# A change to a kernel

A Trainium2 kernel in Tile. Each change is traced through the code before it is run; then its result is given, and at the end why.

## The inputs

From the reference program:

~~~python
D_MODEL = 1024
BATCH = 1
SEQ = 1024
DEPTH = 1
CHUNK = 64
N_META = 16
Q_BLOCK = 128
N_PAD = Q_BLOCK - N_META
PREFIX = N_PAD + N_META
MIX_WIDTH = D_MODEL
RET_HEADS = 4
RET_DV = (MIX_WIDTH // 2) // RET_HEADS
RET_DK = RET_DV // 2
FOX_HEADS = 8
FOX_DH = (MIX_WIDTH // 2) // FOX_HEADS
D_FF = 2816
CONV_W = 3
ROPE_BASE = 10000.0
EPS = 1e-6
NEG = -1e30
RET_QK = RET_HEADS * RET_DK
RET_V = RET_HEADS * RET_DV
FOX_W = FOX_HEADS * FOX_DH
SPLIT_POINTS = (RET_QK, 2 * RET_QK, 2 * RET_QK + RET_V, 2 * RET_QK + 2 * RET_V,
                2 * RET_QK + 2 * RET_V + FOX_W, 2 * RET_QK + 2 * RET_V + 2 * FOX_W,
                2 * RET_QK + 2 * RET_V + 3 * FOX_W)
IN_WIDTH = 2 * RET_QK + 2 * RET_V + 3 * FOX_W + FOX_HEADS
kernel_name = "hymba_retention_fox_convffn_block"
_drawn_inputs = setup_inputs
def setup_inputs(seed: int = 0) -> dict:
    key = jax.random.key(seed)
    ks = jax.random.split(key, 13)
    f32 = jnp.float32
    return {
        "x": jax.random.normal(ks[0], (BATCH, SEQ, D_MODEL), f32),
        "meta_tokens": jax.random.normal(ks[1], (N_META, D_MODEL), f32),
        "attn_norm_g": 1.0 + 0.02 * jax.random.normal(ks[2], (DEPTH, D_MODEL), f32),
        "w_in": jax.random.normal(ks[3], (DEPTH, D_MODEL, IN_WIDTH), f32) * D_MODEL ** -0.5,
        "fox_forget_b": jax.random.uniform(ks[4], (DEPTH, FOX_HEADS), f32, 1.0, 5.0),
        "ret_norm_g": 1.0 + 0.02 * jax.random.normal(ks[5], (DEPTH, RET_V), f32),
        "w_out": jax.random.normal(ks[6], (DEPTH, MIX_WIDTH, D_MODEL), f32) * MIX_WIDTH ** -0.5,
        "ffn_norm_g": 1.0 + 0.02 * jax.random.normal(ks[7], (DEPTH, D_MODEL), f32),
        "w_up": jax.random.normal(ks[8], (DEPTH, D_MODEL, 2 * D_FF), f32) * D_MODEL ** -0.5,
        "conv_w": jax.random.normal(ks[9], (DEPTH, CONV_W, D_FF), f32) * CONV_W ** -0.5,
        "conv_b": 0.02 * jax.random.normal(ks[10], (DEPTH, D_FF), f32),
        "w_down": jax.random.normal(ks[11], (DEPTH, D_FF, D_MODEL), f32) * D_FF ** -0.5,
        "final_norm_g": 1.0 + 0.02 * jax.random.normal(ks[12], (D_MODEL,), f32),
    }
def setup_inputs(seed=0):
    import zlib
    import numpy as np
    out = dict(_drawn_inputs(seed))
    spreads = {}
    factors = {'attn_norm_g': 2.919,
     'ret_norm_g': 6.514,
     'ffn_norm_g': 4.136,
     'conv_b': 6.086,
     'final_norm_g': 2.891}
    for name, (base, spread) in spreads.items():
        noise = np.random.default_rng([zlib.crc32(name.encode()), seed]).standard_normal(out[name].shape)
        drawn = base * np.exp(spread * noise) if base else spread * noise
        out[name] = __import__('jax').numpy.asarray(drawn.astype(out[name].dtype))
    for name, factor in factors.items():
        out[name] = (out[name] * factor).astype(out[name].dtype)
    return out
~~~

## The kernel

This version passes the check below. Parts that the changes do not touch are left out, as marked.

~~~python
from contextlib import ExitStack, nullcontext
import numpy as np
import concourse.bass as bass
import concourse.tile as tile
from concourse import mybir
from concourse.bass import bass_isa
from concourse._compat import with_exitstack
F32 = mybir.dt.float32
F32R = mybir.dt.float32r
AF = mybir.ActivationFunctionType
ALU = mybir.AluOpType
PSUM = bass.MemoryType.PSUM
DRAM = bass.MemoryType.DRAM
P = 128
NM = 16
NF = 1024
NT = NM + NF
Q0 = 14
NQ = NT - Q0
KT = 8
NH_R = 4
NH_F = 8
NFT = 22
EPS = 1e-6
NEG = -1e30
CH_T = [(0, 346), (346, 348), (694, 346)]
CH_Q = [(0, 342), (342, 342), (684, 342)]
TT = [(0, NM)] + [(NM + P * j, P) for j in range(8)]
KTILES = [(P * j, min(P, NT - P * j)) for j in range(9)]
S_AG, S_FG, S_LG, S_RG = 0, 8, 16, 24
S_CW, S_CB, S_FB, S_END = 28, 94, 116, 124
FX = {}
# ... lines 33 to 41 left out
CHUNKS = [(14, 242), (256, 256), (512, 256), (768, 272)]
CW = 272
XG = [0, NM + 256, NM+512, NM+768, NT]
# ... lines 45 to 51 left out
RV = 3
LW = [[max(0, q + n - max(q, P * j)) for j in range(9) if P * j < q + n] for q, n in CHUNKS]
GRP = 2
NATIVE = (2, 3)
NA = 6
NB_ = 0
RB = 2
AHEAD = 1
ND = CHUNKS[3][0] - Q0
GP = 3
WARM = 9
WAB = 2
W0P = 3
NM_ = 2
SCALE = [[], [], [0, 1], [4, 5]]
SC6 = 1
SCP = 0
FIN = 1
RP = [1, 1]
FCH = [(0, 512), (512, 256), (768, 256)]
SUME = [255, 0, 0]
OUTE = [127, 8, 66]
@with_exitstack
def tile_hymba_block(ctx, tc, xt, wrv0, wrv1, wft, wout, wup, wdn, small, cst, rope, dtab, out):
    nc = tc.nc
    act, dve, pool, pe, sp = nc.scalar, nc.vector, nc.gpsimd, nc.tensor, nc.sync
    def f(t):
        return t.bitcast(F32)
    def mk(es, name, bufs=1, **kw):
# ... lines 81 to 99 stand in the diff
    rT = cp.tile([9, P], F32, name="rT")
    rT2 = cp.tile([9, P], F32, name="rT2")
    def split(hi, lo, src, eng_lo):
        act.copy(hi, src)
        eng_lo.tensor_tensor(lo, src, f(hi), op=ALU.subtract)
    def rstd(d, n, src, scale, pl):
        pc, fc = (104, 10) if n == NT else (114, 9)
        ps = bank(pl)
        for c in range(fc):
            pe.matmul(ps[:pc, c:c + 1], lhsT=src[:, c::fc], rhs=ones, start=True, stop=True)
        r = cp.tile([P, 10], F32, tag="rst", name="rst", bufs=2)
        act.activation(r[:pc, :fc], ps[:pc, :fc], AF.Sqrt, bias=epsc[:pc], scale=scale)
        dve.reciprocal(r[:pc, :fc], r[:pc, :fc])
        sp.dma_start(d.rearrange("o (p c) -> (o p) c", c=fc), r[:pc, :fc])
    sp_ = mk(ctx, "st", 2)
    wa = ExitStack()
    xp = mk(wa, "xp")
    xh = xp.tile([P, KT, NT], F32R, name="xh")
# ... lines 118 to 123 stand in the diff
        off = FX[name]
        hs, ls = [], []
        for half in range(2):
# ... lines 127 to 134 stand in the diff
        return hs, ls
    def proj_t(unit, chunks, t0):
        hs, ls = unit
        pss = [bank(pj) for _ in chunks]
        for k in range(KT):
            w_h, w_l = hs[k // 4][:, k % 4, :], ls[k // 4][:, k % 4, :]
            for i, (w_, x_) in enumerate(((w_h, xh), (w_h, xl), (w_l, xh))):
                for ps, (a, n) in zip(pss, chunks):
                    pe.matmul(ps[:, :n], lhsT=w_, rhs=x_[:, k, t0 + a:t0 + a + n],
                              start=(k == 0 and i == 0), stop=(k == KT - 1 and i == 2))
        return pss
    def proj_n(wt, k, ps, t0, c0, w):
        w_h, w_l = wt[k]
        x_h, x_l = xh[:, k, t0:t0 + P], xl[:, k, t0:t0 + P]
        pe.matmul(ps[:, :w], lhsT=x_h, rhs=w_h[:, c0:c0 + w], start=(k == 0), stop=False)
        pe.matmul(ps[:, :w], lhsT=x_h, rhs=w_l[:, c0:c0 + w], start=False, stop=False)
        pe.matmul(ps[:, :w], lhsT=x_l, rhs=w_h[:, c0:c0 + w], start=False, stop=(k == KT - 1))
    def load_rv(p, wr, pool_, k):
        w = RVW[p]
        raw = pool_.tile([P, 520], F32, tag="raw", name="rv_raw", bufs=RV)
# ... lines 155 to 159 left out
    def forget_gates(bb, z):
# ... lines 161 to 164 left out
        act.activation(t1, t1, AF.Exp, scale=-1.0)
# ... lines 166 to 169 left out
        dve.tensor_tensor(t2, t2, t4, op=ALU.add)
        dve.tensor_tensor(t3, t3, t4, op=ALU.add)
        dve.reciprocal(t3, t3)
        dve.tensor_tensor(t1, t1, t3, op=ALU.mult)
        dve.tensor_tensor(t1, t1, t2, op=ALU.mult)
        dve.tensor_scalar(t2, zf, 0.0, None, op0=ALU.min)
        dve.tensor_tensor(t2, t2, t1, op=ALU.subtract)
        tri = bb.tile([P, 2 * P], F32, tag="tri", name="tri")
        sp.dma_start(tri, cst[:, P:3 * P])
        ps = bank(pq)
        pe.matmul(ps[:, :n], lhsT=tri[:, :P], rhs=t2, start=True, stop=True)
        pe.matmul(ps[:, n:2 * n], lhsT=tri[:, P:], rhs=t2, start=True, stop=True)
        cs = bb.tile([P, n], F32, tag="fg3", name="cs")
        cp_ = bb.tile([P, n], F32, tag="fg1", name="cp")
        dve.tensor_scalar(cs, ps[:, :n], -1.0, None, op0=ALU.mult)
        dve.tensor_copy(cp_, ps[:, n:2 * n])
        for j in range(1, 8):
# ... lines 187 to 197 stand in the diff
        dts = []
        for s in range(2):
            dt = bk.tile([P, 514], F32, tag="dt", name="dt", bufs=2)
            sp.dma_start(dt, dtab[2 * p + s])
            dts.append(dt)
        rss = [bb.tile([P, P], F32, tag="rs", name="rs", bufs=2) for _ in range(2)]
        r2s = [None, None]
        if p == 0:
            z = bk.tile([P, 9, NH_F], F32, tag="z", name="z")
            pool.memset(z, 200.0)
        ev = [0]
        for b in range(4):
            T0 = NM + 256 * b
            js = ([0] if b == 0 else []) + [2 * b + 1, 2 * b + 2]
            g0, g1 = TT[js[0]][0], T0 + 256
            qs = Q0 if b == 0 else T0
            nq_ = g1 - qs
            nqs, nks, vns = {}, {}, {}
            rj = rts[max(i for i in range(len(rts)) if XT[i] <= js[-1])]
            for j in js:
                t0, r = TT[j]
# ... lines 219 to 250 left out
            for nm in ("ka", "qa", "ql", "kb", "qb"):
                ops[nm] = bk.tile([P, CW], F32R, tag=nm, name=nm, bufs=2)
                def src(j, r):
# ... lines 254 to 257 left out
                for j in js:
                    t0, r = TT[j]
# ... lines 260 to 265 left out
            for j in js:
                t0, r = TT[j]
# ... lines 268 to 273 left out
                vn = bk.tile([P, 2, 2, P], F32R, tag="vn", name="vn", bufs=5)
# ... lines 275 to 280 left out
            for s in range(2):
                h = 2 * p + s
                k2, q2, ql = ops["ka" if s == 0 else "kb"], ops["qa" if s == 0 else "qb"], ops["ql"]
                hs_ = slice(0, 64) if s == 0 else slice(64, P)
                ls_ = slice(64, P) if s == 0 else slice(0, 64)
                shs, sls = [], []
                for (j, q_) in keys:
                    t0, r = TT[j]
# ... lines 289 to 301 left out
                po = bank(pv)
# ... lines 303 to 308 left out
                for i, (j, q_) in enumerate(keys):
                    r = TT[j][1]
                    n = g1 - q_
                    o_ = po[:, q_ - qs:nq_]
# ... lines 313 to 317 left out
                if b < 3:
# ... lines 319 to 324 left out
                    R = rss[s]
                    tmp = bb.tile([P, P], F32, tag="rtmp", name="rtmp", bufs=1)
# ... lines 327 to 340 left out
        def fin():
            for s in range(2):
                h = 2 * p + s
                sq = bb.tile([P, NQ], F32, tag="rsq", name="rsq")
                act.activation(sq, ots[s], AF.Square)
                if RP[p]:
                    rs_ = bb.tile([P, NQ], F32, tag="rss", name="rss")
                    pool.partition_all_reduce(rs_, sq, P, bass_isa.ReduceOp.add)
                    sp.dma_start(ro_d[h], rs_[0:1, :])
                    r = cp.tile([P, 10], F32, tag="rst", name="rst", bufs=2)
                    ro2 = ro_d[h].rearrange("o (p c) -> (o p) c", c=9)
                    sp.dma_start(r[:114, :9], ro2)
                    act.activation(r[:114, :9], r[:114, :9], AF.Sqrt, bias=epsc[:114], scale=1.0 / P)
                    dve.reciprocal(r[:114, :9], r[:114, :9])
                    sp.dma_start(ro2, r[:114, :9])
                else:
                    rstd(ro_d[h], NQ, sq, 1.0 / P, pv)
                if p == 1:
                    sp.dma_start(mix_d[h], ots[s])
# ... lines 360 to 367 stand in the diff
    sp.dma_start(sm, small)
    pool.memset(ones, 1.0)
    pool.memset(epsc, EPS)
    warm = cp.tile([P, 1], F32, name="warm")
    act.activation(warm, ones, AF.Sqrt)
    xs_ = ExitStack()
    xsp = mk(xs_, "xsp", 3)
    acc = stage("acc")
    XW = max(b - a for a, b in zip(XG, XG[1:]))
    lx = []
    wt0 = []
    zt = xsp.tile([P, 640], F32R, name="zt")
    pool.memset(f(zt), 0.0)
    for _ in range(WARM):
        pe.matmul(bank(pv), lhsT=zt[:, 0:P], rhs=zt[:, P:], start=True, stop=True)
    pool.memset(rT2, 0.0)
    pool.memset(r9, 0.0)
    ps_first = ([bank(pj) for _ in range(3)], [bank(pq) for _ in range(3)])
    def load_x(k, gi):
        c0, c1 = XG[gi], XG[gi + 1]
# ... lines 388 to 397 left out
        else:
            sq = xsp.tile([P, XW], F32, tag="sqx", name="sq", bufs=2)[:, :n]
# ... lines 400 to 406 left out
    def rt_cols(tiles, dst, c0):
        ps = bank(pv)
        for i, (t0, r) in enumerate(tiles):
# ... lines 410 to 413 left out
        for m, i, e in parts:
            r_ = dst[:m, c0 + i:c0 + e]
# ... lines 416 to 431 left out
    ro_d = [dr.tile([1, NQ], F32, name=f"ro{h}") for h in range(4)]
    def norms():
# ... lines 434 to 436 left out
        ps = bank(pv)
# ... lines 438 to 441 left out
        sp.dma_start(rb, rb_d.to_broadcast([P, NT]))
        sp.dma_start(rT2[0:8, :], rb_d[:, 0:NF].rearrange("o (j p) -> (o j) p", p=P))
        sp.dma_start(rT2[8:9, 0:NM], rb_d[:, NF:])
    def norms_k():
        ps = bank(pv)
        pe.transpose(ps[:, :9], rT2, idf[:9, :9])
        act.copy(rtk, ps[:, :9])
    xs_.close()
    bb = mk(ra, "bb")
    fin, ots = retention(0, wt0, ps_first)
    mixg_d = [dr.tile([P, NQ], F32, name=f"mixg{h}") for h in range(7)]
    def gate(h, gt, o, late=False):
        for ps, (a, n) in zip(proj_t(load_ft(f"rg{h}", (dve, pool)[GL[h]], lx[-1] if h == 0 else None), CH_Q, Q0), CH_Q):
            dve.tensor_tensor(gt[:, a:a + n], ps[:, :n], rb[:, Q0 + a:Q0 + a + n], op=ALU.mult)
        act.activation(gt, gt, AF.Silu)
        if late:
            sp.dma_start(o, ro_d[h].to_broadcast([P, NQ]))
            dve.tensor_tensor(gt, gt, o, op=ALU.mult)
# ... lines 460 to 748 stand in the diff
        act.activation(hss[d][:, 0, :], H[d], AF.Copy, scale=g)
        dve.scalar_tensor_tensor(hss[d][:, 1, :], H[d], g, f(hss[d])[:, 0, :], op0=ALU.mult, op1=ALU.subtract)
# ... lines 751 to 762 stand in the diff
    def up(ft):
        hs, ls = [], []
        for half in range(2):
            raw = wu.tile([P, 1024], F32, tag="raw", name="u_raw", bufs=1)
            sp.dma_start(raw, wup[ft, :, half * 1024:(half + 1) * 1024])
            h = wu.tile([P, 4, 2, P], F32R, tag="uh", name="u_hi")
            l = wu.tile([P, 4, 2, P], F32R, tag="ul", name="u_lo")
            split(h.rearrange("p a b c -> p (a b c)"), l.rearrange("p a b c -> p (a b c)"), raw, pool)
            hs.append(h)
            ls.append(l)
        def mm(ab, pss, chunks, t0):
            for k in range(KT):
                wh_, wl_ = hs[k // 4][:, k % 4, ab, :], ls[k // 4][:, k % 4, ab, :]
                for i, (w_, hl) in enumerate(((wh_, 0), (wh_, 1), (wl_, 0))):
                    for ps, (a, n) in zip(pss, chunks):
                        pe.matmul(ps[:, :n], lhsT=w_, rhs=hss[k][:, hl, t0 + a:t0 + a + n],
                                  start=(k == 0 and i == 0), stop=(k == KT - 1 and i == 2))
        pa = [bank(pj) for _ in CH_Q]
        mm(0, pa, CH_Q, 0)
        at = fw.tile([P, NQ], F32, tag="at", name="at")
        for ps, (a, n) in zip(pa, CH_Q):
# ... lines 784 to 789 left out
        act.activation(ca, ca, AF.Silu, bias=sm[:, S_CB + ft:S_CB + ft + 1])
# ... lines 791 to 794 left out
        for ps, (a, n) in zip(pb, chb):
# ... lines 796 to 802 left out
        wh = fw.tile([P, 1024], F32R, tag="dh", name="d_hi", bufs=2)
        wl = fw.tile([P, 1024], F32R, tag="dl", name="d_lo", bufs=2)
        split(wh, wl, wraw, pool)
        return u, wh, wl
    def down(sts, c0, n, d):
        ps = bank(pq)
        for i, (u, wh, wl) in enumerate(sts):
            w_h, w_l = wh[:, d * P:(d + 1) * P], wl[:, d * P:(d + 1) * P]
# ... lines 811 to 815 left out
    prev = []
# ... lines 817 to 825 left out
    on = es.tile([P, P], F32, name="on", bufs=1)
# ... lines 827 to 846 left out
    for ci, (c0, n) in enumerate(FCH):
# ... lines 848 to 857 left out
        ps = bank(pj)
# ... lines 859 to 864 left out
        pr = bank(pv)[:, :n]
# ... lines 866 to 870 left out
        if ci in (0, len(FCH) - 1):
# ... lines 872 to 888 left out
        row = np.concatenate([cw.reshape(NT, 128), sw.reshape(NT, 256)], 1)
        for j, (t0, r) in enumerate(TT):
# ... lines 891 to 897 left out
        same = (k // 64) == (q // 64)
# ... lines 899 to 910 left out
    xt = tr(np.concatenate([a["meta_tokens"], a["x"][0]], 0).T)
# ... lines 912 to 916 left out
    base = {"rg": 1024, "fq": 1536, "fk": 2048, "fv": 2560}
    wft = np.concatenate([pk(c(base[n[:2]] + 128 * int(n[2]), 128)) for n in FX], 1)
    wo = a["w_out"][0].reshape(8, P, 8, P).transpose(2, 1, 0, 3).reshape(8, P, 1024)
    wu = a["w_up"][0].reshape(8, P, 2, NFT, P).transpose(3, 1, 0, 2, 4).reshape(NFT, P, 2048)
# ... lines 921 to 941 left out
~~~

## The check

Each version is built for the chip and then run in the instruction-level simulator with its race detector on. The run must end, and the outputs must be finite and agree with the reference within bounds. A version can fail by a data race, a semaphore race, a deadlock, NaN or inf, wrong values, a read of memory that it has not written, or a refusal by the build. The simulator fills memory that was never written with NaN and refuses most reads of bytes that still belong to an earlier tile. Tile gives a tile its slot at its first write; tiles of one tag take their slots in the order in which the code first writes them, while other ready work may be reordered; a deadlock over slots is found when the kernel is built.

## Change 1, to the kernel above

~~~diff
--- before.py
+++ after.py
@@ -81,19 +81,21 @@
         return es.enter_context(tc.tile_pool(name=name, bufs=bufs, reuse_waits="tile", **kw))
     cp = mk(ctx, "const")
     dr = ctx.enter_context(tc.tile_pool(name="dram", bufs=1, space=DRAM))
-    pj = mk(ctx, "psj", 3, space=PSUM)
-    pq = mk(ctx, "psq", 3, space=PSUM)
-    pv = mk(ctx, "psv", 2, space=PSUM)
+    eps_ = ExitStack()
+    pj = mk(eps_, "psj", 3, space=PSUM)
+    pq = mk(eps_, "psq", 3, space=PSUM)
+    pv = mk(eps_, "psv", 2, space=PSUM)
+    names = {id(pj): "psj", id(pq): "psq", id(pv): "psv"}
     mix_d = [dr.tile([P, NQ], F32, name=f"mix{k}") for k in range(KT)]
     def bank(pl):
-        n = {id(pj): "psj", id(pq): "psq", id(pv): "psv"}[id(pl)]
+        n = names[id(pl)]
         return pl.tile([P, 512], F32, tag=n, name=n)
     sm = cp.tile([P, S_END], F32, name="sm")
     idf = cp.tile([P, P], F32, name="idf")
     idr = cp.tile([P, P], F32R, name="idr")
     ones = cp.tile([P, 1], F32, name="ones")
     epsc = cp.tile([P, 1], F32, name="epsc")
-    nck = cp.tile([P, 9, NH_F], F32, name="nck")
+    c_d = dr.tile([9, NH_F * P], F32, name="c_d")
     rts = [cp.tile([P, 9], F32, name=f"rts{i}") for i in range(len(XG) - 1)]
     rtk = cp.tile([P, 9], F32, name="rtk")
     r9 = cp.tile([P, 9], F32, name="r9")
@@ -118,6 +120,8 @@
     xl = xp.tile([P, KT, NT], F32R, name="xl")
     rb = xp.tile([P, NT], F32, name="rb")
     wf = mk(wa, "wf", 2)
+    wge = ExitStack()
+    wg = mk(wge, "wg", 2)
     def stage(nm, dt=F32):
         return sp_.tile([P, NT], dt, tag="st", name=nm)
     def load_ft(name, eng_lo, after=None):
@@ -127,8 +131,8 @@
             raw = wf.tile([P, 520], F32, tag="raw", name="f_raw", bufs=RB)[:, :512]
             with tc.issue_after(after.ins) if after is not None else nullcontext():
                 sp.dma_start(raw, wft[:, off + half * 512:off + (half + 1) * 512])
-            h = wf.tile([P, 4, P], F32R, tag="fh", name="f_hi")
-            l = wf.tile([P, 4, P], F32R, tag="fl", name="f_lo")
+            h = wg.tile([P, 4, P], F32R, tag="fh", name="f_hi")
+            l = wg.tile([P, 4, P], F32R, tag="fl", name="f_lo")
             split(h, l, raw.rearrange("p (a b) -> p a b", b=P), eng_lo)
             hs.append(h)
             ls.append(l)
@@ -187,11 +191,11 @@
             c = slice(NH_F * j, NH_F * (j + 1))
             dve.tensor_tensor(cp_[:, c], cp_[:, c], cp_[:, NH_F * (j - 1):NH_F * j], op=ALU.add)
         dve.tensor_tensor(cs[:, NH_F:], cs[:, NH_F:], cp_[:, :n - NH_F], op=ALU.subtract)
-        cd = dr.tile([NT, NH_F], F32, name="c_d")
-        sp.dma_start(cd[0:NM, :], cs[0:NM, 0:NH_F])
-        sp.dma_start(cd[NM:, :].rearrange("(j p) h -> p j h", p=P), cs[:, NH_F:].rearrange("p (j h) -> p j h", h=NH_F))
-        sp.dma_start(nck[:, 0:8, :], cd[0:NF, :].rearrange("(j p) h -> p j h", p=P))
-        sp.dma_start(nck[0:NM, 8, :], cd[NF:, :])
+        pst = bank(pq)
+        pe.transpose(pst[:n, :P], cs, idf)
+        ct = bb.tile([P, 2 * P], F32, tag="tri", name="ct")[:n, :P]
+        act.copy(ct, pst[:n, :P])
+        sp.dma_start(c_d.rearrange("j (h p) -> (j h) p", p=P), ct)
     def retention(p, wt, ps_first):
         rw = RVW[p] - 256
         ots = [gp.tile([P, NQ], F32, tag="g", name="ot") for _ in range(2)]
@@ -360,8 +364,8 @@
             if p == 0:
                 forget_gates(bb, z)
         return fin, ots
-    fa, fv, fe = ExitStack(), ExitStack(), ExitStack()
-    gp = mk(fa, "gp", 2, side="right")
+    eg = ExitStack()
+    gp = mk(eg, "gp", 2, side="right")
     ra = ExitStack()
     wr = mk(ra, "wr")
     bk = mk(ra, "bk")
@@ -460,289 +464,352 @@
             sp.dma_start(o, mix_d[h])
         dve.scalar_tensor_tensor(gt, gt, sm[:, S_RG + h:S_RG + h + 1], o, op0=ALU.mult, op1=ALU.mult)
         sp.dma_start(mixg_d[h] if late else mix_d[h], gt)
-    def scale_rows(k, eng):
-        raw, rc = [gp.tile([P, NQ], F32, tag="g", name=n) for n in ("sraw", "src")]
+    def scale_rows(k):
+        raw, rc = stage("sraw")[:, :NQ], stage("src")[:, :NQ]
         sp.dma_start(raw, mix_d[k])
-        if k < 4:
-            sp.dma_start(rc, ro_d[k].to_broadcast([P, NQ]))
-        else:
-            for s in range(2):
-                sp.dma_start(rc[64 * s:64 * s + 64], ri_d[k - 4][s:s + 1, :].to_broadcast([64, NQ]))
-        eng.tensor_tensor(raw, raw, rc, op=ALU.mult)
+        sp.dma_start(rc, ro_d[k].to_broadcast([P, NQ]))
+        dve.tensor_tensor(raw, raw, rc, op=ALU.mult)
         sp.dma_start(mixg_d[k], raw)
-    if FIN == 0:
-        fin()
     gate(0, stage("gate")[:, :NQ], ots[0])
-    if FIN == 1:
-        fin()
+    fin()
     wt1 = [load_rv(1, wr, bb, k) for k in range(KT)]
     gate(1, stage("gate")[:, :NQ], ots[1])
-    if FIN == 2:
-        fin()
     norms_k()
     retention(1, wt1, None)[0]()
+    for k in range(2):
+        scale_rows(k)
+    for h in (2, 3):
+        gt, o = [gp.tile([P, NQ], F32, tag="g", name=n) for n in ("gate", "aux")]
+        gate(h, gt, o, True)
     ra.close()
-    fpp = [mk(fe, "fpe"), mk(fa, "fpo", side="right")]
-    fp = mk(fa, "fp", 2, side="right")
-    rs_d = [dr.tile([2, NQ], F32, name=f"rs{p}") for p in range(4)]
-    ri_d = [dr.tile([2, NQ], F32, name=f"ri{p}") for p in range(4)]
+    wge.close()
+    eg.close()
+    eps_.close()
+    ef = ExitStack()
+    pS, pT, pO, pj = (mk(ef, n, 2, space=PSUM) for n in ("psS", "psT", "psO", "psD"))
+    names.update({id(pS): "psS", id(pT): "psT", id(pO): "psO", id(pj): "psD"})
+    fa = ExitStack()
+    fp = mk(fa, "fp", 1, side="right")
+    wg = mk(wa, "wx", 4)
     NS = 1152
-    lo_i = [0]
-    def fox_pair(p, vp):
-        fx = fpp[p % 2]
-        qa = fx.tile([P, NT], F32R, tag="fqa", name="fqa")
-        qb = fx.tile([P, NT], F32R, tag="fqb", name="fqb")
-        ql = fx.tile([P, NT], F32R, tag="fql", name="fql")
-        st = stage("qst")
-        for ps, (a, n) in zip(proj_t(load_ft(f"fq{p}", dve), CH_Q, Q0), CH_Q):
-            dve.scalar_tensor_tensor(st[:, Q0 + a:Q0 + a + n], ps[:, :n], 0.125, rb[:, Q0 + a:Q0 + a + n],
-                                     op0=ALU.mult, op1=ALU.mult)
-        qr = slice(Q0, NT)
-        act.copy(qa[0:64, qr], st[0:64, qr])
-        act.copy(qb[64:P, qr], st[64:P, qr])
-        dve.tensor_tensor(ql[0:64, qr], st[0:64, qr], f(qa)[0:64, qr], op=ALU.subtract)
-        dve.tensor_tensor(ql[64:P, qr], st[64:P, qr], f(qb)[64:P, qr], op=ALU.subtract)
-        sp.dma_start(f(qa)[64:P, qr], f(qa)[0:64, qr])
-        sp.dma_start(f(qb)[0:64, qr], f(qb)[64:P, qr])
-        ka = fx.tile([P, NS], F32R, tag="fka", name="fka")
-        kb = fx.tile([P, NS], F32R, tag="fkb", name="fkb")
-        pool.memset(f(ka)[:, NT:], 0.0)
-        pool.memset(f(kb)[:, NT:], 0.0)
-        kst = stage("kst")
-        for ps, (a, n) in zip(proj_t(load_ft(f"fk{p}", dve), CH_T, 0), CH_T):
-            c = slice(a, a + n)
-            dve.tensor_tensor(kst[:, c], ps[:, :n], rb[:, c], op=ALU.mult)
-            act.copy(ka[0:64, c], kst[0:64, c])
-            act.copy(kb[64:P, c], kst[64:P, c])
-            dve.tensor_tensor(ka[64:P, c], kst[0:64, c], f(ka)[0:64, c], op=ALU.subtract)
-            dve.tensor_tensor(kb[0:64, c], kst[64:P, c], f(kb)[64:P, c], op=ALU.subtract)
-        vst = stage("vst")
-        for ps, (a, n) in zip(proj_t(load_ft(f"fv{p}", dve), CH_T, 0), CH_T):
-            act.copy(vst[:, a:a + n], ps[:, :n])
-        while todo:
-            todo.pop(0)()
-        vts = []
-        for g0 in (0, 4, 8):
-            js = list(range(g0, min(9, g0 + 4)))
-            ps = bank(pv)
-            for j in js:
-                k0, r = KTILES[j]
-                pe.transpose(ps[:r, (j - g0) * P:(j - g0 + 1) * P], vst[:, k0:k0 + r], idf)
-            for j in js:
-                r = KTILES[j][1]
-                if p in NATIVE:
-                    vt = vp.tile([P, 3, 64], F32, tag="vt", name="vn", bufs=13)
-                    pool.memset(vt[:, 1, :], 1.0)
-                    act.activation(vt[:r, 0:3:2, :], ps[:r, (j - g0) * P:(j - g0 + 1) * P].rearrange("p (b c) -> p b c", c=64),
-                                   AF.Copy, scale=rtk[:r, j:j + 1])
-                    vts.append(vt)
-                    continue
-                vt = vp.tile([P, 6, 64], F32R, tag="vt", name="vt", bufs=13)
-                pool.memset(f(vt)[:, 1, :], 1.0)
-                pool.memset(f(vt)[:, 4, :], 0.0)
-                v4 = ps[:r, (j - g0) * P:(j - g0 + 1) * P].rearrange("p (b c) -> p b c", c=64)
-                sc = rtk[:r, j:j + 1]
-                act.activation(vt[:r, 0:3:2, :], v4, AF.Copy, scale=sc)
-                dve.scalar_tensor_tensor(vt[:r, 3:6:2, :], v4, sc, f(vt)[:r, 0:3:2, :], op0=ALU.mult, op1=ALU.subtract)
-                vts.append(vt)
+    qrs = [fp.tile([P, P], F32R, name=f"qr{i}") for i in range(4)]
+    for t in qrs:
+        pool.memset(f(t), 0.0)
+    m7 = []
+    mtri = fp.tile([P, P], F32R, name="mtri")
+    mrem = fp.tile([P, NM], F32R, name="mrem")
+    mk_ = stage("mk")
+    mb_ = mk_[:, P + NM:P + 2 * NM]
+    pool.memset(mk_[:, 0:P + 2 * NM], 0.0)
+    pool.affine_select(mk_[:, 0:P], mk_[:, 0:P], pattern=[[-1, P]], compare_op=ALU.is_ge, fill=NEG, base=0,
+                       channel_multiplier=1)
+    pool.affine_select(mk_[:, P:P + NM], mk_[:, P:P + NM], pattern=[[-1, NM]], compare_op=ALU.is_ge, fill=NEG, base=0,
+                       channel_multiplier=1)
+    pool.affine_select(mb_, mb_, pattern=[[-1, NM]], compare_op=ALU.is_ge, fill=NEG, base=-NM, channel_multiplier=1)
+    pool.affine_select(mb_, mb_, pattern=[[0, NM]], compare_op=ALU.is_ge, fill=0.0, base=-NM, channel_multiplier=1)
+    dve.tensor_tensor(mrem, mk_[:, P:P + NM], mb_, op=ALU.add)
+    dve.tensor_copy(mtri, mk_[:, 0:P])
+    class Pair:
+        pass
+    pairs = [Pair() for _ in range(4)]
+    units_w = [f"{n}{p}" for p in range(4) for n in ("fq", "fk", "fv")]
+    raws = {}
+    wts = {}
+    def w_dma(u):
+        if u < len(units_w):
+            off = FX[units_w[u]]
+            raws[u] = []
+            for hf in range(2):
+                raw = wf.tile([P, 520], F32, tag="raw", name="f_raw", bufs=RB)[:, :512]
+                sp.dma_start(raw, wft[:, off + hf * 512:off + (hf + 1) * 512])
+                raws[u].append(raw)
+    def w_split(u):
+        if u < len(units_w):
+            wts[u] = []
+            for raw in raws.pop(u):
+                h = wg.tile([P, 4, P], F32R, tag="fh", name="f_hi")
+                l = wg.tile([P, 4, P], F32R, tag="fl", name="f_lo")
+                split(h, l, raw.rearrange("p (a b) -> p a b", b=P), dve)
+                wts[u].append((h, l))
+    def q_half(pr, s):
+        h_, o_ = (slice(0, 64), slice(64, P)) if s == 0 else (slice(64, P), slice(0, 64))
+        qh = fp.tile([P, NT], F32R, tag="q2h", name="q2h", bufs=3)
+        ql = fp.tile([P, NT], F32R, tag="q2l", name="q2l", bufs=3)
+        act.copy(qh[h_], pr.qst[h_])
+        dve.tensor_tensor(ql[h_], pr.qst[h_], f(qh)[h_], op=ALU.subtract)
+        sp.dma_start(f(qh)[o_], f(qh)[h_])
+        sp.dma_start(f(ql)[o_], f(ql)[h_])
+        pr.q[s] = (qh, ql)
+    def k_half(pr, s):
+        h_, o_ = (slice(0, 64), slice(64, P)) if s == 0 else (slice(64, P), slice(0, 64))
+        k2 = fp.tile([P, NT], F32R, tag="k2", name="k2", bufs=3)
+        act.copy(k2[h_], pr.kst[h_])
+        dve.tensor_tensor(k2[o_], pr.kst[h_], f(k2)[h_], op=ALU.subtract)
+        pr.k[s] = k2
+    def dense(hooks):
+        w_dma(0)
+        w_split(0)
+        u = 0
+        for p in range(4):
+            pr = pairs[p]
+            pr.q, pr.k = [None, None], [None, None]
+            for nm in ("q", "k"):
+                w_dma(u + 1)
+                st = stage(f"{nm}st")
+                for ci, (a, n) in enumerate(CH_T):
+                    ps = bank(pj)
+                    for k in range(KT):
+                        w_h, w_l = (t[:, k % 4, :] for t in wts[u][k // 4])
+                        for i, (w_, x_) in enumerate(((w_h, xh), (w_h, xl), (w_l, xh))):
+                            pe.matmul(ps[:, :n], lhsT=w_, rhs=x_[:, k, a:a + n],
+                                      start=(k == 0 and i == 0), stop=(k == KT - 1 and i == 2))
+                            yield
+                    if nm == "q":
+                        dve.scalar_tensor_tensor(st[:, a:a + n], ps[:, :n], 0.125, rb[:, a:a + n],
+                                                 op0=ALU.mult, op1=ALU.mult)
+                    else:
+                        dve.tensor_tensor(st[:, a:a + n], ps[:, :n], rb[:, a:a + n], op=ALU.mult)
+                    if ci == 0:
+                        w_split(u + 1)
+                if nm == "q":
+                    pr.qst = st
+                    q_half(pr, 0)
+                    if p == 0:
+                        q_half(pr, 1)
+                    else:
+                        hooks.append(lambda pr=pr: q_half(pr, 1))
+                else:
+                    pr.kst = st
+                    k_half(pr, 0)
+                    k_half(pr, 1)
+                u += 1
+            w_dma(u + 1)
+            va = fp.tile([P, 9, 2, P], F32R, tag="va", name="va", bufs=2)
+            pool.memset(f(va)[:, 8, :, :], 0.0)
+            for g0 in (0, 4, 8):
+                ps = bank(pj)
+                js = range(g0, min(9, g0 + 4))
+                for j in js:
+                    t0, r = KTILES[j]
+                    c = (j - g0) * P
+                    for k in range(KT):
+                        w_h, w_l = (t[:, k % 4, :] for t in wts[u][k // 4])
+                        for i, (w_, x_) in enumerate(((w_h, xh), (w_l, xh), (w_h, xl))):
+                            pe.matmul(ps[:r, c:c + P], lhsT=x_[:, k, t0:t0 + r], rhs=w_,
+                                      start=(k == 0 and i == 0), stop=(k == KT - 1 and i == 2))
+                            yield
+                for j in js:
+                    r = KTILES[j][1]
+                    c = (j - g0) * P
+                    sc = rtk[:r, j:j + 1]
+                    for s in range(2):
+                        v = ps[:r, c + 64 * s:c + 64 * s + 64]
+                        hi = va[:r, j, s, 64 * s:64 * s + 64]
+                        act.activation(hi, v, AF.Copy, scale=sc)
+                        dve.scalar_tensor_tensor(va[:r, j, s, 64 - 64 * s:P - 64 * s], v, sc, f(hi),
+                                                 op0=ALU.mult, op1=ALU.subtract)
+                if g0 == 0:
+                    w_split(u + 1)
+            pr.v = va
+            u += 1
+    ORDER = (7, 0, 6, 1, 5, 2, 4, 3)
+    units = []
+    for p in range(4):
+        units += [(p, 0, j) for j in ORDER] + [(p, 0, 8)] + [(p, 1, j) for j in ORDER]
+    st_ = {}
+    def bias_rows(d, n, h):
+        sp.dma_start(d[:, 0:NM], c_d[0:1, h * P:h * P + NM].to_broadcast([n, NM]))
+        sp.dma_start(d[:, NM:].rearrange("p (j c) -> p j c", c=P),
+                     c_d[1:9, h * P:(h + 1) * P].unsqueeze(0).to_broadcast([n, 8, P]))
+    def load_bias(p, s):
+        pr = pairs[p]
+        if s == 0:
+            pr.b = [None, None]
+            pr.br = fp.tile([P, NT], F32, tag="br", name="br")
+            for i in range(2):
+                bias_rows(pr.br[16 * i:16 * i + 16], 16, 2 * p + i)
+        pr.b[s] = fp.tile([P, NT], F32, tag="bias", name="bias", bufs=2)
+        bias_rows(pr.b[s], P, 2 * p + s)
+    def blocks(w):
+        return [(a, min(512, w - a)) for a in range(0, w, 512)]
+    def part_a(u):
+        p, s, j = u
+        pr = pairs[p]
+        rem = j == 8
+        R, w = (32, NT) if rem else (P, P * (j + 1))
+        S = fp.tile([P, NS], F32, tag="S", name="S", bufs=3)
+        if rem:
+            for i in range(2):
+                for hl in range(2):
+                    pool.tensor_copy(qrs[2 * i + hl][:, 16 * i:16 * i + 16], f(pr.q[i][hl])[:, NF:NT])
+            pool.memset(S[0:32, NT:], 0.0)
+        nm = fp.tile([P, 4], F32, tag="nm", name="nm", bufs=6)
+        bs = blocks(w)
+        prev = 3.0e38
+        for bi, (a, n) in enumerate(bs):
+            ps = bank(pS)
+            last = bi == len(bs) - 1
+            if rem:
+                seq = [(qrs[2 * i + hl], pr.k[i][:, a:a + n]) for i in range(2) for hl in range(2)]
+            else:
+                seq = [(pr.q[s][hl][:, P * j:P * j + P], pr.k[s][:, a:a + n]) for hl in range(2)]
+            for i, (l_, r_) in enumerate(seq):
+                pe.matmul(ps[:, :n], lhsT=l_, rhs=r_, start=(i == 0), stop=(not last and i == len(seq) - 1))
+            if last:
+                m_ = n if rem else P
+                pe.matmul(ps[:, n - m_:n], lhsT=idr, rhs=mrem if rem else mtri, start=False, stop=True)
+            bias = pr.br if rem else pr.b[s]
+            dve.tensor_tensor_reduce(out=S[:R, a:a + n], in0=ps[:R, :n], in1=bias[:R, a:a + n], scale=-1.0,
+                                     scalar=prev, op0=ALU.add, op1=ALU.min, accum_out=nm[:R, bi:bi + 1])
+            prev = nm[:R, bi:bi + 1]
+        sm_ = fp.tile([P, 2], F32, tag="sums", name="sums", bufs=4)
+        act.activation(S[:R, :w], S[:R, :w], AF.Exp, scale=-1.0, bias=prev, accum_out=sm_[:R, 0:1])
+        st_[u] = (S, sm_, R, w)
+    def part_n(u):
+        S, sm_, R, w = st_[u]
+        dve.reciprocal(sm_[:R, 1:2], sm_[:R, 0:1])
+        pool.tensor_scalar(S[:R, :w], S[:R, :w], sm_[:R, 1:2], 1.0, op0=ALU.mult, op1=ALU.mult)
+    def part_b(u):
+        p, s, j = u
+        S, sm_, R, w = st_[u]
+        pts = []
+        n_p = 9 if j == 8 else j + 1
+        per = 9 if j == 8 else 4
+        for g0 in range(0, n_p, per):
+            ii = range(g0, min(n_p, g0 + per))
+            T = bank(pT)
+            for i in ii:
+                pe.transpose(T[:, (i - g0) * R:(i - g0 + 1) * R], S[:R, P * i:P * i + P], idf[:R, :R])
+            n = len(ii) * R
+            ph = fp.tile([P, 512], F32R, tag="ph", name="ph", bufs=3)
+            pl = fp.tile([P, 512], F32R, tag="pl", name="pl", bufs=3)
+            act.copy(ph[:, :n], T[:, :n])
+            dve.tensor_tensor(pl[:, :n], T[:, :n], f(ph)[:, :n], op=ALU.subtract)
+            pts += [(ph[:, (i - g0) * R:(i - g0 + 1) * R], pl[:, (i - g0) * R:(i - g0 + 1) * R]) for i in ii]
+        st_[u] = pts
+    obank = {}
+    def collect(p, s, ps, c0, n, o0):
+        pr = pairs[p]
+        h_, x_ = (slice(0, 64), slice(64, P)) if s == 0 else (slice(64, P), slice(0, 64))
+        if not hasattr(pr, "o"):
+            pr.o = fp.tile([P, NQ], F32, tag="o", name="o")
+            pr.n = 0
+        tmp = fp.tile([P, 512], F32, tag="otmp", name="otmp", bufs=2)
+        act.copy(tmp[h_, :n], ps[x_, c0:c0 + n])
+        dve.tensor_tensor(pr.o[h_, o0:o0 + n], ps[h_, c0:c0 + n], tmp[h_, :n], op=ALU.add)
+        pr.n += n
         if p == 3:
-            m7.append(stage("m7h", F32R)[:, :NQ])
-            m7.append(stage("m7l", F32R)[:, :NQ])
-        for ci in range(4):
-            for s in range(2):
-                todo.append(fox_chunk(p, s, ci, (ka, kb)[s], (qa, qb)[s], ql, vts, vp))
-                while len(todo) > AHEAD:
-                    todo.pop(0)()
-    def fox_done(p, s, ci, vp):
-        if s == 0:
+            act.copy(m7[0][h_, o0:o0 + n], pr.o[h_, o0:o0 + n])
+            dve.tensor_tensor(m7[1][h_, o0:o0 + n], pr.o[h_, o0:o0 + n], f(m7[0])[h_, o0:o0 + n], op=ALU.subtract)
+        elif pr.n == 2 * NQ:
+            sp.dma_start(mixg_d[4 + p], pr.o)
+    def part_c(u):
+        p, s, j = u
+        pr = pairs[p]
+        pts = st_.pop(u)
+        if j == 8:
+            ps = bank(pO)
+            for ss in range(2):
+                for i, hl in enumerate(pts):
+                    for e, t in enumerate(hl):
+                        pe.matmul(ps[:, 16 * ss:16 * ss + 16], lhsT=pr.v[:, i, ss, :], rhs=t[:, 16 * ss:16 * ss + 16],
+                                  start=(i == 0 and e == 0), stop=(i == 8 and e == 1))
+            for ss in range(2):
+                collect(p, ss, ps, 16 * ss, 16, NF - Q0)
             return
-        if p == 3 and ci == SC6:
-            scale_rows(6, pool if SCP else dve)
-        if p == 3 and ci == 2:
-            inverse_sums(p, ND, 13)
-            raw, rc = [gp.tile([P, NQ], F32, tag="g", name=n)[:, :ND] for n in ("m7raw", "m7rc")]
-            sp.dma_start(raw, mix_d[7][:, 0:ND])
-            for s in range(2):
-                sp.dma_start(rc[64 * s:64 * s + 64], ri_d[p][s:s + 1, 0:ND].to_broadcast([64, ND]))
-            dve.tensor_tensor(raw, raw, rc, op=ALU.mult)
-            split(m7[0][:, 0:ND], m7[1][:, 0:ND], raw, pool)
-        if p < 3 and ci == 3:
-            inverse_sums(p, NQ, 9)
-    def inverse_sums(p, n, c):
-        m = n // c
-        rsm = fp.tile([P, 2, 13], F32, tag="rsum", name="rsum")
-        for s in range(2):
-            sp.dma_start(rsm[:m, s, :c], rs_d[p][s:s + 1, 0:n].rearrange("o (p c) -> (o p) c", c=c))
-        dve.reciprocal(rsm[:m, :, :c], rsm[:m, :, :c])
-        for s in range(2):
-            sp.dma_start(ri_d[p][s:s + 1, 0:n].rearrange("o (p c) -> (o p) c", c=c), rsm[:m, s, :c])
-    def fox_chunk(p, s, ci, k2, q2, ql, vts, vp):
-        h = 2 * p + s
-        hs_ = slice(0, 64) if s == 0 else slice(64, P)
-        qs, qn = CHUNKS[ci]
-        lw = LW[ci]
-        lt = fp.tile([P, max(map(sum, LW))], F32, tag="lt", name="lt", bufs=3)
-        def lv(j, r, a, e, m=1):
-            c = sum(lw[:j])
-            if m == 1:
-                b = c - (CHUNKS[ci][1] - lw[j])
-                return lt[:r, b + a:b + e]
-            return lt[:r, c:c + m * lw[j]].rearrange("p (m n) -> p m n", n=lw[j])
-        mx = fp.tile([P, CW], F32, tag="mx", name="mx", bufs=2)
-        tl = []
-        for j, (k0, r) in enumerate(KTILES):
-            o = max(qs, k0) - qs
-            if o >= qn:
-                break
-            tl.append((j, k0, r, o))
-            n = qn - o
-            ps = bank(pq)
-            pe.matmul(ps[:, :n], lhsT=k2[:, k0:k0 + P], rhs=q2[:, qs + o:qs + qn], start=True, stop=False)
-            pe.matmul(ps[:, :n], lhsT=k2[hs_, k0:k0 + P], rhs=ql[hs_, qs + o:qs + qn], start=False, stop=True)
-            act.activation(lv(j, r, o, qn), ps[:r, :n], AF.Identity, bias=nck[:r, j, h:h + 1])
-            if k0 + r > qs:
-                dn = min(qn, k0 + r - qs) - o
-                pool.affine_select(lv(j, r, o, o + dn), lv(j, r, o, o + dn), pattern=[[1, dn]], compare_op=ALU.is_ge,
-                                   fill=NEG, base=qs + o - k0, channel_multiplier=-1)
-            if j == 1:
-                if o > 0:
-                    dve.tensor_copy(mx[:, 0:o], lv(0, P, 0, o))
-                dve.tensor_tensor(mx[:, o:qn], lv(0, P, o, qn), lv(1, P, o, qn), op=ALU.max)
-            elif j > 1:
-                dve.tensor_tensor(mx[:r, o:qn], mx[:r, o:qn], lv(j, r, o, qn), op=ALU.max)
-        mb = fp.tile([P, CW], F32, tag="mb", name="mb", bufs=2)
-        pool.partition_all_reduce(mb[:, :qn], mx[:, :qn], P, bass_isa.ReduceOp.max)
-        def rest():
-            fox_values(p, s, ci, vts, vp, tl, lv, mb)
-            fox_done(p, s, ci, vp)
-        return rest
-    def fox_values(p, s, ci, vts, vp, tl, lv, mb):
-        hs_ = slice(0, 64) if s == 0 else slice(64, P)
-        qs, qn = CHUNKS[ci]
-        full = [t for t in tl if t[3] == 0]
-        gn = 3 if p in NATIVE else GRP
-        groups = [full[i:i + gn] for i in range(0, len(full), gn)] + [[t] for t in tl if t[3] > 0]
-        po = bank(pv)
-        for g in groups:
-            j0, r, o, m = g[0][0], g[0][2], g[0][3], len(g)
-            n = qn - o
-            l_ = lv(j0, r, o, qn, m)
-            mb_ = mb[:r, o:qn] if m == 1 else mb[:r, o:qn].unsqueeze(1).to_broadcast([r, m, n])
-            lo_i[0] += 1
-            (pool if p in NATIVE and lo_i[0] % 3 == 0 else dve).tensor_tensor(l_, l_, mb_, op=ALU.subtract)
-            act.activation(l_, l_, AF.Exp)
-            if p in NATIVE:
-                for j, _, _, _ in g:
-                    vj = vts[j].rearrange("p a b -> p (a b)")
-                    pe.matmul(po[:, o:qn], lhsT=vj[:r, s * 64:s * 64 + P], rhs=lv(j, r, o, qn),
-                              start=(j == 0), stop=(j == tl[-1][0]))
-                continue
-            ph = vp.tile([P, GRP, CW], F32R, tag="ph", name="ph", bufs=3)
-            pl = vp.tile([P, GRP, CW], F32R, tag="pl", name="pl", bufs=2)
-            ph_, pl_ = (ph[:r, 0, :n], pl[:r, 0, :n]) if m == 1 else (ph[:r, :m, :n], pl[:r, :m, :n])
-            dve.tensor_copy(ph_, l_)
-            (dve if lo_i[0] % 3 == 0 else pool).tensor_tensor(pl_, l_, f(ph_), op=ALU.subtract)
-            for i, (j, _, _, _) in enumerate(g):
-                vj = vts[j].rearrange("p a b -> p (a b)")
-                v1 = vj[:r, s * 64:s * 64 + P]
-                v2 = vj[:r, 192 + s * 64:192 + s * 64 + P]
-                fin = j == tl[-1][0]
-                o_ = po[:, o:qn]
-                pe.matmul(o_, lhsT=v1, rhs=ph[:r, i, :n], start=(j == 0), stop=False)
-                pe.matmul(o_, lhsT=v1, rhs=pl[:r, i, :n], start=False, stop=False)
-                pe.matmul(o_, lhsT=v2, rhs=ph[:r, i, :n], start=False, stop=fin)
-        of = fp.tile([P, CW], F32, tag="of", name="of", bufs=2)
-        c = slice(qs - Q0, qs - Q0 + qn)
-        row = 64 if s == 0 else 0
-        if p == 3 and ci == 3:
-            os_ = slice(64, P) if s == 0 else slice(0, 64)
-            dve.reciprocal(of[hs_, :qn], po[os_, :qn])
-            dve.tensor_tensor(of[hs_, :qn], po[hs_, :qn], of[hs_, :qn], op=ALU.mult)
-            act.copy(m7[0][hs_, c], of[hs_, :qn])
-            dve.tensor_tensor(m7[1][hs_, c], of[hs_, :qn], f(m7[0])[hs_, c], op=ALU.subtract)
-            return
-        act.copy(of[:, :qn], po[:, :qn])
-        sp.dma_start(mix_d[4 + p][hs_, c], of[hs_, :qn])
-        sp.dma_start(rs_d[p][s:s + 1, c], of[row:row + 1, :qn])
+        g = j // 4
+        if (p, s, g) not in obank:
+            obank[p, s, g] = [bank(pO), 0]
+        ob = obank[p, s, g]
+        ps = ob[0]
+        c = (j % 4) * P
+        for i, hl in enumerate(pts):
+            for e, t in enumerate(hl):
+                pe.matmul(ps[:, c:c + P], lhsT=pr.v[:, i, s, :], rhs=t,
+                          start=(i == 0 and e == 0), stop=(i == j and e == 1))
+        ob[1] += 1
+        if ob[1] == 4:
+            q0 = Q0 if g == 0 else 0
+            collect(p, s, ps, q0, 512 - q0, 512 * g + q0 - Q0)
     def load_m(k, m):
         raw = f(m)[:, 1, :]
-        act.dma_start(raw, mixg_d[k])
+        sp.dma_start(raw, mixg_d[k])
         split(m[:, 0, :], m[:, 1, :], raw, dve)
         ms.append((m[:, 0, :], m[:, 1, :]))
-    def load_wa(d, pl, n):
-        w = pl.tile([P, 2, NA * P], F32R, tag="uw", name="wo_w", bufs=n)
-        raw = stage("w0raw")[:, :NA * P] if d == 0 else pl.tile([P, NA * P], F32, tag="raw", name="wo_raw", bufs=1)
-        sp.dma_start(raw, wout[d, :, 0:NA * P])
-        split(w[:, 0, :], w[:, 1, :], raw, pool if d else dve)
-        return w[:, 0, :], w[:, 1, :]
-    m7, todo, ms = [], [], []
-    vp = mk(fv, "fv", side="right")
-    for p in range(4):
-        if p == 2:
-            while todo:
-                todo.pop(0)()
-            fv.close()
-            vp = mk(fa, "fn", side="right")
-            mp = mk(fa, "mp", side="right")
-        if p == GP:
-            for h in (2, 3):
-                gt, o = [gp.tile([P, NQ], F32, tag="g", name=n) for n in ("gate", "aux")]
-                gate(h, gt, o, True)
-        for k in SCALE[p]:
-            scale_rows(k, pool if SCP else dve)
-            if p > 1 and k < NM_:
-                load_m(k, mp.tile([P, 2, NQ], F32R, tag=f"m{k}", name="m_sp"))
-        if p == W0P:
-            w0 = load_wa(0, mp, 1)
-        fox_pair(p, vp)
-    while todo:
-        todo.pop(0)()
-    fe.close()
-    wa.close()
-    hl_ = mk(ctx, "hl")
-    H = [hl_.tile([P, NQ], F32, name=f"H{d}") for d in range(KT)]
+    ms = []
+    ENG = {mybir.EngineType.PE, mybir.EngineType.DVE, mybir.EngineType.Activation, mybir.EngineType.Pool}
+    PERIOD = 17
+    hooks = []
+    dn = dense(hooks)
+    NDENSE = KT * 3 * (3 + 3 + 9)
     so = ExitStack()
-    ma = mk(so, "ma")
-    wb = mk(so, "wb")
-    sa = ExitStack()
-    wA = mk(sa, "wA", 2)
-    for k in range(len(ms), 7):
-        load_m(k, ma.tile([P, 2, NQ], F32R, tag="m" if k < 6 else "m6", name="m_sp", bufs=6 - NM_ if k < 6 else 1))
+    with tc.manual_schedule(engines=ENG):
+        done = 0
+        def run(n):
+            nonlocal done
+            for _ in range(n):
+                if next(dn, StopIteration) is StopIteration:
+                    return
+                done += 1
+        load_bias(0, 0)
+        run(NDENSE)
+        for t in range(len(units) + 3):
+            p, at = divmod(t, PERIOD)
+            if p < 3:
+                want = NDENSE + p * NDENSE + (at + 1) * NDENSE // PERIOD
+                run((want - done) // 2)
+            elif p == 3 and at == 0:
+                run(1 << 30)
+                wa.close()
+                hl_ = mk(ctx, "hl")
+                H = [hl_.tile([P, NQ], F32, name=f"H{d}") for d in range(KT)]
+                ma = mk(so, "ma")
+                m7 += [stage("m7h", F32R)[:, :NQ], stage("m7l", F32R)[:, :NQ]]
+                for d in range(KT):
+                    sp.dma_start(H[d], xt[:, d * NT + Q0:(d + 1) * NT])
+            if p == 3 and at in (3, 5, 7, 9, 11, 13, 15):
+                load_m(len(ms), ma.tile([P, 2, NQ], F32R, tag="m", name="m_sp", bufs=7))
+            if 0 <= t - 2 < len(units):
+                part_b(units[t - 2])
+            if t < len(units):
+                part_a(units[t])
+                if at == 0:
+                    load_bias(p, 1)
+                if at == 8:
+                    while hooks:
+                        hooks.pop(0)()
+                if at == 12 and p < 3:
+                    load_bias(p + 1, 0)
+            if p < 3:
+                run(want - done)
+            if 0 <= t - 1 < len(units):
+                part_n(units[t - 1])
+            if t - 3 >= 0:
+                part_c(units[t - 3])
     ms.append(m7)
-    def wo_mm(pss, wh, wl, ks):
-        for k in ks:
-            kk = k - ks[0]
-            for i, (w_, hl) in enumerate(((wh, 0), (wh, 1), (wl, 0))):
-                for ps, (a, n) in zip(pss, CH_Q):
-                    pe.matmul(ps[:, :n], lhsT=w_[:, kk * P:(kk + 1) * P], rhs=ms[k][hl][:, a:a + n],
-                              start=(k == ks[0] and i == 0), stop=(k == ks[-1] and i == 2))
-    for d in range(KT):
-        if d > 0:
-            wh, wl = load_wa(d, wA, WAB)
-        else:
-            wh, wl = w0
-        xr = wA.tile([P, NQ], F32, tag="xr", name="xr")
-        sp.dma_start(xr, xt[:, d * NT + Q0:(d + 1) * NT])
-        pss = [bank(pj) for _ in CH_Q]
-        wo_mm(pss, wh, wl, list(range(NA)))
-        for ps, (a, n) in zip(pss, CH_Q):
-            dve.tensor_tensor(H[d][:, a:a + n], ps[:, :n], xr[:, a:a + n], op=ALU.add)
-    sa.close()
     fa.close()
+    ef.close()
+    pj = mk(ctx, "psj", 3, space=PSUM)
+    pq = mk(ctx, "psq", 3, space=PSUM)
+    pv = mk(ctx, "psv", 2, space=PSUM)
+    names.update({id(pj): "psj", id(pq): "psq", id(pv): "psv"})
     fh = ExitStack()
     hp = mk(fh, "hp", side="right")
-    wu = mk(fh, "wu", 3, side="right")
     hss = [hp.tile([P, 2, NQ], F32R, name=f"hs{d}") for d in range(KT)]
     wo = mk(so, "wo")
     acc2 = wo.tile([P, NQ], F32, name="acc2")
     for d in range(KT):
-        raw = wb.tile([P, (KT - NA) * P], F32, tag="raw", name="wb_raw", bufs=2)
-        sp.dma_start(raw, wout[d, :, NA * P:])
-        wh = wb.tile([P, (KT - NA) * P], F32R, tag="uh", name="wb_h", bufs=3)
-        wl = wb.tile([P, (KT - NA) * P], F32R, tag="ul", name="wb_l", bufs=3)
+        raw = wo.tile([P, 1024], F32, tag="raw", name="wo_raw", bufs=2)
+        sp.dma_start(raw, wout[d])
+        wh = wo.tile([P, 1024], F32R, tag="uh", name="wo_h", bufs=2)
+        wl = wo.tile([P, 1024], F32R, tag="ul", name="wo_l", bufs=2)
         split(wh, wl, raw, pool)
         pss = [bank(pj if d % 2 == 0 else pq) for _ in CH_Q]
-        wo_mm(pss, wh, wl, list(range(NA, KT)))
+        for k in range(KT):
+            for i, (w_, hl) in enumerate(((wh, 0), (wh, 1), (wl, 0))):
+                for ps, (a, n) in zip(pss, CH_Q):
+                    pe.matmul(ps[:, :n], lhsT=w_[:, k * P:(k + 1) * P], rhs=ms[k][hl][:, a:a + n],
+                              start=(k == 0 and i == 0), stop=(k == KT - 1 and i == 2))
         for ps, (a, n) in zip(pss, CH_Q):
             dve.tensor_tensor(H[d][:, a:a + n], ps[:, :n], H[d][:, a:a + n], op=ALU.add)
         g = sm[:, S_FG + d:S_FG + d + 1]
@@ -751,12 +818,13 @@
         if d == 0:
             act.activation(acc2, H[d], AF.Square)
         else:
-            sq = ma.tile([P, 2, NQ], F32, tag="m", name="sq3", bufs=6 - NM_)[:, 0, :]
+            sq = wo.tile([P, NQ], F32, tag="sq3", name="sq3", bufs=2)
             act.activation(sq, H[d], AF.Square)
             (pool if d < 6 else dve).tensor_tensor(acc2, acc2, sq, op=ALU.add)
     rb2d = dr.tile([1, NQ], F32, name="rb2_d")
     rstd(rb2d, NQ, acc2, 1.0 / 1024, pv)
     so.close()
+    wu = mk(fh, "wu", 3, side="right")
     fw = mk(ctx, "fw")
     rb2 = fw.tile([P, NQ], F32, name="rb2")
     sp.dma_start(rb2, rb2d.to_broadcast([P, NQ]))
~~~

### Trace

1. Hunks in order.
 - PSUM pools `pj/pq/pv` move from `ctx` to `eps_`, and `bank` looks names up in a mutable `names`. `nck` goes and a DRAM tile `c_d` [9, 1024] comes.
 - `wg` (tags `fh`, `fl`) is split from `wf` under `wge`.
 - `forget_gates` transposes `cs` through a `pq` bank into `ct` (tag `tri`) and stores `c_d`.
 - `fa/fv/fe` give way to `eg` for `gp`.
 - `scale_rows` uses two `stage` tiles. Gates 2 and 3 run before `ra.close()`.
 - The FoX part is rewritten: pool `fp` (tags `q2h`, `q2l`, `k2`, `va`, `br`, `bias`, `S`, `nm`, `sums`, `ph`, `pl`, `o`, `otmp`), PSUM pools `psS/psT/psO/psD` of 2, a generator `dense`, and a loop inside `tc.manual_schedule(engines=ENG)`.
 - The output projection uses `wo` tiles of 1024 columns, `sq3` moves to `wo`, and `wu` opens after `so.close()`.

2. PSUM. The first set is 3 + 3 + 2 = 8 banks, closed by `eps_.close()`. The second is 4 pools × 2 = 8 banks, closed by `ef.close()` before the third set of 8. The Trainium skill's PSUM page gives 8 banks of 2 KiB. `names.update` follows each rebinding, and `proj_t` reads `pj` late. This closes.

3. `forget_gates`: `cs` is [128, 72], so `pst[:72, :128]` and `ct` [72, 128] agree with `c_d.rearrange("j (h p) -> (j h) p", p=P)`, 72 rows. `bias_rows` reads row 0, columns h·128 to h·128+16, then rows 1 to 8: 16 + 1024 = 1040 columns. The names and bytes match.

4. Pool nesting. Left side: `xp`, `wf`, `wg`, then `wr`, `bk`, `bb`. `ra.close()` precedes `wge.close()`, and `wx` then follows `wf`. `gp` on the right closes before `fp` opens. `wa.close()` precedes `hl_` and `ma`. The nesting holds.

5. Space during FoX, bytes per partition.
 - `fp`: `qr` 2048, `mtri` 512, `mrem` 64, `q2h`+`q2l`+`k2` 9 × 4160 = 37440, `va` 18432, `br` 4160, `bias` 8320, `S` 13824, `nm` 192, `sums` 128, `ph`+`pl` 12288, `o` 4128, `otmp` 4096. Sum 105632.
 - Left: constants about 2656, `st` 8320, `xp` 70720, `wf` 4160, `wx` 16384. Sum 102240.
 - Total 207872 against about 208 KiB. It fits.
 - After `wa.close()`: 2656 + 8320 + 8 × 4128 + 7 × 8224 + 105632 = 207200, which fits.
 - Projection: 2656 + 8320 + 33024 + 57568 + `wo` 36960 + `hp` 65792 = 204320, which fits.

6. Generator counts. Each pair yields 72 (q) + 72 (k) + 216 (v) = 360 = `NDENSE`. `run(360)` stops at pair 0's last yield, before `pr.v = va`. At t = 0, `want` = 360 + 21 = 381 and `run(10)` resumes it, so `pr.v` exists before `part_c` at t = 3. That closes.

7. Weights. Each unit takes two `fh` and two `fl` tiles out of 4. `w_split(u+1)` runs inside unit u, so it displaces unit u-1, whose matmuls are already past. `raw` has 2 buffers: `w_dma(u+1)` follows `split` of u. No cycle here.

8. `q2h`, 3 buffers. Pair 0 takes two and pair 1 half 0 takes the third. Pair 1 half 1 is deferred: `hooks.append(lambda pr=pr: q_half(pr, 1))`, run at `at == 8`, after `part_a(units[8])`. Unit 8 is (0, 0, 8), the last user of pair 0's `q[0]` through `pool.tensor_copy(qrs[...], ...)`. The needed slot's readers thus all stand earlier in the code. Pair 2 half 0 comes near `at` 3 of period 1, after pair 0's half 1 ended at `at` 16. `q2h` and `q2l` close. `qst` lives until the hook: `kst` takes the other `st` slot, and the next `qst` is later.

9. `k2`, also `bufs=3`. Is half 1 deferred likewise? The code says `k_half(pr, 0)` then `k_half(pr, 1)`, both at once. Slots: pair 0 `k[0]` in slot 0, `k[1]` in slot 1, pair 1 `k[0]` in slot 2. Pair 1 `k[1]` needs slot 0 or 1, so it must wait for pair 0's `k[0]` at the earliest.

10. When does it come? Pair 1's k phase ends at yield 144 of its dense work. At `at` = 5 the target is 6·360//17 = 127; at `at` = 6 it is 7·360//17 = 148. In t = 6 the first `run` makes 10 (137); after `part_a(units[6])` the second makes 11 (148). Resuming past yield 144 evacuates the last k chunk and calls both `k_half`. So `act.copy(k2[h_], pr.kst[h_])` for the fourth `k2` stands in the code at t = 6.

11. Who still reads pair 0's `k[0]`? `ORDER` is (7, 0, 6, 1, 5, 2, 4, 3). `units[6]` is (0, 0, 4), `units[7]` is (0, 0, 3) and `units[8]` is (0, 0, 8). Both later units read `pr.k[0]`: `pr.k[s][:, a:a + n]` at t = 7, and `pr.k[i][:, a:a + n]` with i = 0 at t = 8. The slot is released only after the PE matmuls of t = 8.

12. Can PE reach those with ACT stopped at that copy? Inside `manual_schedule`, PE, DVE, ACT and Pool are all in `ENG`; the name and the interleaved code show that code order is meant to stand on them. The skill's PSUM page calls the ScalarE and VectorE queues strict FIFO.
 - ACT waits at the copy for the slot.
 - DVE next has `dve.tensor_tensor(k2[o_], pr.kst[h_], f(k2)[h_], ...)`, which needs that copy, so DVE stops too.
 - PE at t = 7: one block of 512 into a `pS` bank, whose reader `dve.tensor_tensor_reduce` stands behind the stopped DVE instruction.
 - PE at t = 8: `blocks(1040)` gives 512, 512, 16, three `pS` banks. With 2 banks and one held by t = 7, the second block needs a DVE reduce that cannot run.
 - The last `k[0]` read is the third block.

 The cycle is ACT copy → release of `k[0]` → PE unit 8 → `pS` bank → DVE reduce → DVE subtract → ACT copy. Before that, PE also meets `part_b` transposes whose `pT` banks are emptied by ACT and DVE instructions behind the same stop.

13. Could the other slot break it? `k[1]` of pair 0 is first used at t = 8 and last read at t = 16, later still. No slot helps.

14. Remaining places. `va` with 2 buffers: pair 1 takes the second; pair 2's comes in period 1 after 144 yields, when pair 0's `part_c` units (through t = 19, i.e. `at` 2) are past. `bias` has 2: `load_bias(p+1, 0)` at `at == 12` follows half 0's last use at t = 7. `br` has 1: its reader was t = 8. `mrem` and `mtri` are written before the loop. `collect` takes one PSUM input per DVE instruction. These close.

15. Weighing: the only fault found is the slot cycle on `k2`, certain under the kept order and found at the build. It would dissolve only if the scheduler could move unit 7 and 8 work on ACT and DVE ahead of the waiting copy, which the manual schedule over those engines speaks against. The forecast is a deadlock.

Verdict before the run: it deadlocks (chance of passing: 7 in 100).

### Result

The version deadlocked.

~~~text
DeadlockException: Deadlock detected!
Tile br_4424 (needed by I-4425, InstDMACopy from kernel.py::621) is waiting for a slot of tag 'br' (without tag= or offset=, a tile's tag is its name) of pool 'fp' (bufs=1); all of that tag's slots are held by br_3140.
Tile bias_4429 (needed by I-4430, InstDMACopy from kernel.py::621) is waiting for a slot of tag 'bias' (without tag= or offset=, a tile's tag is its name) of pool 'fp' (bufs=2); all of that tag's slots are held by bias_3145, bias_3658.
Tile f_raw_4701 (needed by I-4702, InstDMACopy from kernel.py::524) is waiting for a slot of tag 'raw' of pool 'wf' (bufs=2); all of that tag's slots are held by f_raw_4013, f_raw_4015.
Tile k2_4010 (needed by I-4011, InstTensorCopy from kernel.py::546) is waiting for a slot of tag 'k2' (without tag= or offset=, a tile's tag is its name) of pool 'fp' (bufs=3); all of that tag's slots are held by k2_3354, k2_3357, k2_4007.
If the tiles on a line above must be live at the same time, raise bufs= for their tag or give some of them another tag.
  line 1005, in kernel: with tile.TileContext(nc, schedule_with_timeline_sim=True) as tc:
~~~

## Trying a fix

Steps 9 to 12 found it: `k2_4010` waits at the copy of `k_half` (kernel.py::546), with `k2_3354`, `k2_3357` and `k2_4007` holding all three slots. The fourth write must follow unit 8's reads in code order, as `q_half` already does through `hooks`, without more space.

~~~diff
--- before.py
+++ after.py
@@ -582,5 +582,8 @@
                     pr.kst = st
                     k_half(pr, 0)
-                    k_half(pr, 1)
+                    if p == 0:
+                        k_half(pr, 1)
+                    else:
+                        hooks.append(lambda pr=pr: k_half(pr, 1))
                 u += 1
             w_dma(u + 1)
~~~

At `at == 8` the last reads of the older pair's `k[0]` already precede the new write, and the next pair's `k[0]` reuses `k[1]` after its period ends. `kst` now lives two steps longer, but the next `stage` request comes in the following period. No bytes are added. The `br`, `bias` and `raw` lines should clear as followers; the remaining risk is a fault hidden later, in the space total or the pool handover. Chance of passing: 82 in 100.

The patched version passed the check.

The run confirms the cause and the patch; the patched version was not run on a chip. The patch cures the fault: the fourth write follows the last reader of its slot. For pairs 1 to 3 it gives up the early writing of the second half, now at `at` 8 instead of 6. Raising `bufs` of `k2` to 4 is another place, at 4160 more bytes per partition; no run tested it.

## Why change 1 failed

The rule decides it: a slot is freed only after the last use of the tile in it, and under `manual_schedule` over ACT, DVE, PE and Pool a write must not wait for a use that itself depends on work queued behind that write. The rule comes from the message and the code. Before the change no `k2` tag existed: `ka` and `kb` came from `fpp[p % 2]`, and these engines were under no manual schedule, so ready work could move ahead.

On a chip. The build stops while the instructions are being ordered, so no program exists and nothing reaches a chip.

The trace in hindsight. The forecast was right, by the right cause. Steps 10 to 12 decided it, and the passing patch, which moves only the late half, bears them out.

Step 5 is false in "constants about 2656": the printed constant tiles, padded to 32 bytes, come to 3168. The totals become 208384, 207712 and 204832, still under about 212,800.

Step 12 rested partly on reading `manual_schedule` from its name; the results support that. It closed the ring through `pS` banks; for the earlier stop at the `part_b` transposes it named only the `pT` banks. `part_b(units[5])` at t = 7 also awaits the reciprocal of `part_n(units[5])`, which stands behind the stopped DVE subtract. The message does not name the PE link; it is read from the code order, in which the reciprocal comes first.

To carry over. When interleaved work under a manual schedule allocates from a shared tag, find the loop trip at which each new tile is first written, and check that the last use of the slot it needs stands earlier in the code, or else that this use depends on nothing queued behind the waiting write.
